# A change to a kernel

A Trainium2 kernel in Tile for eight cores. Each change is traced through the code before it is run; then its result is given, and at the end why.

## The inputs

From the reference program:

~~~python
D_MODEL = 1024
BATCH = 1
SEQ = 256
DEPTH = 1
MOBA_HEADS = 8
MOBA_HEAD_DIM = 64
MOBA_WIDTH = MOBA_HEADS * MOBA_HEAD_DIM
MOBA_BLOCK = 256
MOBA_TOPK = 3
MOBA_QCHUNK = 16
HGRN_HEADS = 4
HGRN_EXPAND = 128
HGRN_HEAD_DIM = 128
HGRN_WIDTH = HGRN_HEADS * HGRN_EXPAND
HGRN_CHUNK = 64
IN_SIZES = (MOBA_WIDTH, MOBA_WIDTH, MOBA_WIDTH,
            HGRN_WIDTH, HGRN_WIDTH, HGRN_WIDTH, HGRN_WIDTH,
            D_MODEL, D_MODEL)
IN_COLS = sum(IN_SIZES)
PEER_HEADS = 8
PEER_NKEYS = 128
PEER_EXPERTS = PEER_NKEYS * PEER_NKEYS
PEER_KEY_DIM = 128
PEER_HALF = PEER_KEY_DIM // 2
PEER_TOPK = 16
PEER_TOKEN_CHUNK = 512
DEEPNORM_ALPHA = (2.0 * DEPTH) ** 0.25
DEEPNORM_BETA = (8.0 * DEPTH) ** -0.25
LN_EPS = 1e-5
RMS_EPS = 1e-6
kernel_name = "hybrid_moba_hgrn2_peer_deepnorm_adaln"
F32 = jnp.float32
_drawn_inputs = setup_float32
def setup_float32(seed: int = 0) -> dict:
    key = jax.random.key(0)
    ks = jax.random.split(key, 20)
    D, L = D_MODEL, DEPTH
    n = jax.random.normal
    return {
        'x': n(ks[0], (BATCH, SEQ, D), F32),
        'c': n(ks[1], (BATCH, D), F32),
        'w_ada': n(ks[2], (L, D, 6 * D), F32) * (0.5 * D ** -0.5),
        'b_ada': n(ks[3], (L, 6 * D), F32) * 0.01,
        'w_in': n(ks[4], (L, D, IN_COLS), F32) * D ** -0.5,
        'w_branch_a': n(ks[5], (L, MOBA_WIDTH, D), F32) * (MOBA_WIDTH ** -0.5 * DEEPNORM_BETA),
        'w_branch_b': n(ks[6], (L, HGRN_WIDTH, D), F32) * (HGRN_WIDTH ** -0.5 * DEEPNORM_BETA),
        'w_out': n(ks[7], (L, D, D), F32) * (D ** -0.5 * DEEPNORM_BETA),
        'hgrn_lb': 1.0 + 0.1 * n(ks[8], (L + 1, HGRN_WIDTH), F32),
        'hgrn_norm_g': 1.0 + 0.01 * n(ks[9], (L, HGRN_WIDTH), F32),
        'ln1_g': 1.0 + 0.01 * n(ks[10], (L, D), F32),
        'ln1_b': 0.01 * n(ks[11], (L, D), F32),
        'peer_wq': n(ks[12], (L, D, PEER_HEADS * PEER_KEY_DIM), F32) * D ** -0.5,
        'peer_subkeys': n(ks[13], (L, PEER_HEADS, 2, PEER_NKEYS, PEER_HALF), F32) * PEER_HALF ** -0.5,
        'peer_u': n(ks[14], (L, PEER_EXPERTS, D), F32) * D ** -0.5,
        'peer_v': n(ks[15], (L, PEER_EXPERTS, D), F32) * DEEPNORM_BETA,
        'ln2_g': 1.0 + 0.01 * n(ks[16], (L, D), F32),
        'ln2_b': 0.01 * n(ks[17], (L, D), F32),
    }
def setup_float32(seed=0):
    import zlib
    import numpy as np
    out = dict(_drawn_inputs(seed))
    spreads = {}
    factors = {'b_ada': 5.304,
     'hgrn_lb': 23.841,
     'hgrn_norm_g': 200.0,
     'ln1_g': 66.909,
     'ln1_b': 66.349,
     'ln2_g': 194.414,
     'ln2_b': 188.271,
     'w_branch_a': 2.78}
    for name, (base, spread) in spreads.items():
        noise = np.random.default_rng([zlib.crc32(name.encode()), seed]).standard_normal(out[name].shape)
        drawn = base * np.exp(spread * noise) if base else spread * noise
        out[name] = __import__('jax').numpy.asarray(drawn.astype(out[name].dtype))
    for name, factor in factors.items():
        out[name] = (out[name] * factor).astype(out[name].dtype)
    return out
def setup_inputs():
    return {k: jnp.asarray(v).astype(jnp.bfloat16) for k, v in setup_float32(0).items()}
~~~

## The kernel

This version passes the check below. Parts that the changes do not touch are left out, as marked.

~~~python
import numpy as np
import ml_dtypes
import concourse.bass as bass
import concourse.tile as tile
from concourse import mybir
from concourse.kernels.custom_comms.mesh import (
    tile_mesh_allgather_device,
    tile_mesh_alltoall_device,
    tile_mesh_reducescatter_device,
)
ACT = mybir.ActivationFunctionType
OP = mybir.AluOpType
AX = mybir.AxisListType
BF = mybir.dt.bfloat16
F32 = mybir.dt.float32
U32 = mybir.dt.uint32
G = [list(range(8))]
ALPHA = 2.0 ** 0.25
NOSYNC = mybir.DependencyInfo(mybir.DependencyClass.NoSync, mybir.DependencyReason.DATA)
SYNC = mybir.DependencyInfo(mybir.DependencyClass.Sync, mybir.DependencyReason.DATA)
ALL = ("core_a", "core_b", "hbm")
SEGLEN = [16, 8, 5, 4, 3, 2, 2, 2] + [1] * 8
ENG = {mybir.EngineType.PE, mybir.EngineType.SP, mybir.EngineType.Activation, mybir.EngineType.DVE, mybir.EngineType.Pool}
GR = ((0, 16), (16, 8), (24, 8))
START = [int(v) for v in np.concatenate([[0], np.cumsum(SEGLEN)[:-1]])]
NC_ = sum(SEGLEN)
def input_shard_spec():
    return {
        "c": (None, ALL),
        "w_ada": (None, ALL, None),
        "w_branch_a": (None, None, ALL),
        "w_branch_b": (None, None, ALL),
        "w_out": (None, None, ALL),
        "hgrn_lb": (None, ("core_a", "core_b")),
        "hgrn_norm_g": (None, ALL),
        "peer_u": (None, ALL, None),
        "peer_v": (None, ALL, None),
    }
def _consts():
    c = np.zeros((128, 3, 128), np.float32)
    c[:, 0] = np.eye(128)
    c[:, 1] = np.arange(128)[None, :]
    s = np.arange(128)[:, None]
    t = np.arange(128)[None, :]
    c[:, 2] = ((s // 64) == (t // 64)) & (s <= t)
    d = np.zeros((128, 3, 16), np.float32)
    d[:, 0] = np.asarray(START)[None]
    d[:, 1] = np.asarray([0] + SEGLEN[:-1])[None]
    d[:, 2] = np.arange(16)[None]
    bias = np.zeros((8, 128, 384), np.float32)
    q = np.arange(128)[:, None]
    for h in range(8):
        sl = 2.0 ** -(h + 1)
# ... lines 54 to 60 left out
def kernel(tc, ins, outs):
    nc = tc.nc
    V, S, P, T = nc.vector, nc.scalar, nc.gpsimd, nc.tensor
    cst_np, bias_np, sel_np = _consts()
    sel_d = nc.inline_tensor(sel_np, name="sel_np")
    cst_d = nc.inline_tensor(cst_np, name="cst_np")
    bias_d = nc.inline_tensor(bias_np, name="bias_np")
    with tc.sbuf_pool(name="sb", bufs=1) as sb, \
            tc.sbuf_pool(name="us", bufs=6) as us, \
            tc.sbuf_pool(name="wk", bufs=2) as wk, \
            tc.psum_pool(name="pt", bufs=2) as pt, \
            tc.psum_pool(name="pm", bufs=2) as pm, \
            tc.psum_pool(name="pa", bufs=4) as pa, \
            tc.manual_schedule(engines=ENG):
        def st(name, shape, dt=F32, tag=None):
            return sb.tile(shape, dt, name=name, tag=tag or name)
        def tr():
            return pt.tile([128, 1024], BF, name="trp", tag="tr")
        def mm():
            return pm.tile([128, 512], F32, name="mmp", tag="mm")
        def acc():
            return pa.tile([128, 512], F32, name="accp", tag="acc")
        cT = st("cT", [128, 1], BF)
        nc.sync.dma_start(out=cT[:], in_=ins["c"][0:1, :].rearrange("a p -> p a"))
        wada = st("wada", [128, 6144], BF, "big12")
        S.dma_start(out=wada[:, 0:2048], in_=ins["w_ada"][0, :, 0:2048])
        xn = st("xn", [128, 2, 1024], BF)
        nc.sync.dma_start(out=xn[:], in_=ins["x"][0].rearrange("(a p) d -> p a d", p=128))
        cst = st("cst", [128, 432], BF)
        S.dma_start(out=cst[:], in_=cst_d[:, :])
        S.preload_act_table_set("natural_log_exp_and_others")
        pid = nc.sync.partition_id()
        ident = cst[:, 0:128]
        iota = cst[:, 128:256]
        hmask = cst[:, 256:384]
        k3c = cst[:, 384:432].rearrange("p (n a) -> p n a", n=3)
        ones = st("ones", [128, 128], BF)
        V.memset(ones[:], 1.0)
        prm = [st("prm%d" % i, [n, 128], BF) for i, n in enumerate((64, 32))]
        for t in prm:
            V.memset(t[:], 0.0)
# ... lines 102 to 107 left out
        rst = st("rst", [128, 256])
        V.memset(rst[:], 1.0)
        V.memset(rst[:].rearrange("p (n t) -> p n t", n=4)[:, :, 0:1], 0.0)
        bulk = []
        def dep(later, earlier):
            tc.add_manual_dep(later.ins, earlier.ins.name, SYNC, reason="load order")
        def bload(out, in_, depth=5):
            i = nc.sync.dma_start(out=out, in_=in_)
            if len(bulk) >= depth:
                dep(i, bulk[-depth])
            bulk.append(i)
            return i
        win = st("win", [128, 8, 960], BF, "big15")
        wsrc = ins["w_in"][0]
        def wload(col, off, n):
            bload(win[:, :, col:col + n], wsrc[:, bass.ds(off, n)].rearrange("(k p) n -> p k n", p=128))
# ... lines 124 to 127 left out
        def hload(kh, col, off, depth=4):
            bload(win[:, 4 * kh:4 * kh + 4, col:col + 128],
                  wsrc[512 * kh:512 * kh + 512, bass.ds(off, 128)].rearrange("(k p) n -> p k n", p=128), depth)
# ... lines 131 to 143 left out
        bias = st("bias", [128, 384], BF)
        bload(bias[:], bias_d[bass.ds(p128, 128), :])
        for i, nm in enumerate(("ln1_g", "ln1_b", "ln2_g", "ln2_b")):
# ... lines 147 to 149 left out
        wab = st("wab", [128, 8, 128], BF)
# ... lines 151 to 156 left out
        sel = st("sel", [128, 8])
        bload(sel[:], sel_d[bass.ds(p128, 128), :])
        wout = st("wout", [128, 8, 128], BF)
        bload(wout[:], ins["w_out"][0].rearrange("(k p) n -> p k n", p=128), 3)
        usrc = ins["peer_u"][0].rearrange("(l p) d -> p l d", p=128)
        uns = []
        def uload(l):
            un = us.tile([128, 1024], BF, name="un")
            bload(un[:], usrc[:, l, :], 3)
            uns.append(un)
        for l in range(8):
            uload(l)
        sk = st("sk", [128, 8, 128], BF)
        bload(sk[:], ins["peer_subkeys"][0].rearrange("h p n d -> n h p d"), 3)
        wq = st("wq", [128, 8, 1024], BF, "big16")
        wqsrc = ins["peer_wq"][0].rearrange("(k p) n -> p k n", p=128)
        for k in range(8):
            bload(wq[:, k, :], wqsrc[:, k, :], 3)
        for l in range(8, 16):
            uload(l)
        bload(wada[:, 5120:6144], ins["w_ada"][0, :, 5120:6144], 3)
        vt = st("vt", [128, 16, 1024], BF)
        vsrc = ins["peer_v"][0].rearrange("(l p) d -> p l d", p=128)
        for l in range(16):
            bload(vt[:, l, :], vsrc[:, l, :], 3)
        def sig(dst, ps):
            S.activation(dst, ps, ACT.Exp, scale=-1.0)
            S.activation(dst, dst, ACT.Ln, bias=1.0)
            S.activation(dst, dst, ACT.Exp, scale=-1.0)
        def warm(n):
            ps = mm()
            for _ in range(n):
                T.matmul(ps[:, 0:128], ones[:], ones[:], start=True, stop=True)
# ... lines 190 to 196 left out
        adaT = st("adaT", [128, 48])
        def ada_part(j0, j1, nm):
            n = j1 - j0
            ps = mm()
            for j in range(j0, j1):
                T.matmul(ps[:, 2 * (j - j0):2 * (j - j0) + 2], wada[:, 128 * j:128 * j + 128], chl[:], start=True, stop=True)
            part = st("adap" + nm, [128, n])
            V.tensor_reduce(part[:], ps[:, 0:2 * n].rearrange("p (j a) -> p j a", a=2), AX.X, OP.add)
            got = st("adag" + nm, [128, 8, n])
            tile_mesh_allgather_device(tc, got[:], part[:], "R p f -> S p R f", replica_groups=G, stream="ada" + nm)
            return got
        def ada_sum(got, j0, j1):
            V.tensor_reduce(adaT[:, j0:j1], got[:].rearrange("p s j -> p j s"), AX.X, OP.add)
        warm(20)
        got = ada_part(0, 16, "a")
        k3 = st("k3", [128, 3, 16, 16], BF)
        P.tensor_copy(k3[:], k3c.unsqueeze(3).to_broadcast([128, 3, 16, 16]))
        iotaE = st("iotaE", [128, 128, 8], BF)
        P.tensor_copy(iotaE[:], iota.unsqueeze(2).to_broadcast([128, 128, 8]))
        hT = st("hT", [128, 8, 256], BF)
        KS = ((0, 1, 2, 3), (4, 5, 6), (7,))
        tx = [tr(), tr(), None]
        warm(6)
        tx[2] = pm.tile([128, 256], BF, name="mmx", tag="mm")
# ... lines 221 to 225 left out
        ptv = pa.tile([128, 1024], BF, name="ptv", tag="acc")
# ... lines 227 to 239 left out
        lb = st("lb", [128, 3])
        V.tensor_tensor(lb[:, 0:1], prmT[:, 48:49], prmT[:, 49:50], OP.subtract)
        sig(lb[:, 0:1], lb[:, 0:1])
        V.tensor_scalar(lb[:, 1:2], lb[:, 0:1], -1.0, 1.0, OP.mult, OP.add)
        V.tensor_scalar(lb[:, 2:3], lb[:, 0:1], 1.0, None, OP.subtract)
        uth = [st("ut%d" % i, [128, 8, 8, 128], BF) for i in range(2)]
        def utr(l):
            t_ = tr()
            for k in range(8):
                T.transpose(t_[:, 128 * k:128 * k + 128], uns[l][:, 128 * k:128 * k + 128], ident)
            return t_
        def uev(l, t_, eng):
            dst = uth[l // 8][:, l % 8, :, :].rearrange("p k e -> p (k e)")
            if eng is V:
                V.tensor_copy(dst, t_[:])
            else:
                S.activation(dst, t_[:], ACT.Copy)
        KORD = (0, 4, 1, 5, 2, 3, 6, 7)
        def projT(ps, col, m):
            for k in KORD:
                T.matmul(ps, win[:, k, col:col + m], hT[:, k, :], start=(k == 0), stop=(k == 7))
        p_f = acc()
        projT(p_f[:, 0:256], 576, 128)
# ... lines 263 to 266 left out
        lf = st("lf", [128, 256])
        S.activation(lf[:], f[:], ACT.Ln, bias=lb[:, 0:1], scale=lb[:, 1:2])
        kk = st("kk", [128, 256])
# ... lines 270 to 272 left out
        qs_ = st("qs_", [128, 256])
        sig(qs_[:], p_q[:, 0:256])
        b3 = b[:].rearrange("p (n t) -> p n t", n=4)
        dl = st("dl", [128, 4, 64])
        V.tensor_tensor(dl[:], b3[:, :, 63:64].to_broadcast([128, 4, 64]), b3, OP.subtract)
        dr = st("dr", [128, 4, 64])
        V.tensor_tensor(dr[:], b3, b3[:, :, 32:33].to_broadcast([128, 4, 64]), OP.subtract)
        drf = dr[:].rearrange("p n t -> p (n t)")
        e1 = st("e1", [128, 256])
        e2 = st("e2", [128, 256])
        e3 = st("e3", [128, 256])
        e4 = st("e4", [128, 256])
        qd = st("qd", [128, 256], BF)
# ... lines 286 to 343 left out
        am = wk.tile([128, 2, 128], BF, name="am")
# ... lines 345 to 358 left out
        sga = st("sga", [128, 256])
        sgb = st("sgb", [128, 256])
# ... lines 361 to 391 left out
        yall = st("yall", [128, 8, 256], BF)
# ... lines 393 to 412 left out
        mix = st("mix", [128, 256], BF)
        V.tensor_tensor(mix[:], sga[:], sgb[:], OP.add)
        mall = st("mall", [128, 8, 256], BF, "xn")
        tile_mesh_allgather_device(tc, mall[:], mix[:], "R p f -> S p R f", replica_groups=G)
        ada_sum(got, 16, 40)
        V.tensor_tensor(adaT[:, 16:40], adaT[:, 16:40], prmT[:, 16:40], OP.add)
        gt1 = st("gt1", [128, 9])
        V.tensor_tensor(gt1[:, 0:8], adaT[:, 16:24], sel[:], OP.mult)
        V.tensor_reduce(gt1[:, 8:9], gt1[:, 0:8], AX.X, OP.add)
        LN1G, LN1B, LN2G, LN2B = (prmT[:, 52 + 8 * i:60 + 8 * i] for i in range(4))
        gm = st("gm", [128, 8])
        bm = st("bm", [128, 8])
        V.tensor_scalar(adaT[:, 32:40], adaT[:, 32:40], 1.0, None, OP.add)
        V.tensor_tensor(gm[:], LN1G, adaT[:, 32:40], OP.mult)
        V.tensor_tensor(bm[:], LN1B, adaT[:, 32:40], OP.mult)
        V.tensor_tensor(bm[:], bm[:], adaT[:, 24:32], OP.add)
        for l in range(4):
            uev(l, utr(l), (S, V)[l % 2])
        p_out = acc()
        for k in range(8):
            T.matmul(p_out[:, 0:256], wout[:, k, :], mall[:, k, :], start=(k == 0), stop=(k == 7))
        osend = st("osend", [128, 8, 32], F32, "e1")
        V.scalar_tensor_tensor(osend[:].rearrange("p r t -> p (r t)"), p_out[:, 0:256], gt1[:, 8:9], xoT[:], OP.mult, OP.add)
        orecv = st("orecv", [128, 8, 32], F32, "e2")
        tile_mesh_alltoall_device(tc, orecv[:], osend[:], replica_groups=G)
        for l in range(4, 7):
            uev(l, utr(l), (S, V)[l % 2])
        def bc(ap8, n=32):
            return ap8.unsqueeze(2).to_broadcast([128, 8, n])
        def ln_stats(r, nm, n):
            sq = st("sq" + nm, [128, 8, n], F32, {"1": "e4"}.get(nm))
            S.activation(sq[:], r, ACT.Square)
            red = st("red" + nm, [128, 2, n])
            V.tensor_reduce(red[:, 0], r.rearrange("p k t -> p t k"), AX.X, OP.add)
            V.tensor_reduce(red[:, 1], sq[:].rearrange("p k t -> p t k"), AX.X, OP.add)
            return red
        def ln_apply(r, red, nm, n, gain):
# ... lines 450 to 453 left out
            S.activation(var[:], ps[:, 0:n], ACT.Square)
            V.tensor_tensor(var[:], ps[:, n:2 * n], var[:], OP.subtract)
            S.activation(var[:], var[:], ACT.Ln, bias=eps_l[:])
            S.activation(var[:], var[:], ACT.Exp, scale=-0.5)
            z = st("z" + nm, [128, 8, n], F32, {"1": "dr"}.get(nm))
            V.tensor_tensor(z[:], r, mu, OP.subtract)
            zg = st("zg" + nm, [128, 8, n], F32, {"1": "dl"}.get(nm))
            V.tensor_tensor(zg[:], z[:], bc(gain, n), OP.mult)
            rb = var[:].unsqueeze(1).to_broadcast([128, 8, n])
            V.tensor_tensor(zg[:], zg[:], rb, OP.mult)
            return z, zg, rb
        r2 = orecv
        red1 = ln_stats(r2[:], "1", 32)
        z1, h2, rb1 = ln_apply(r2[:], red1, "1", 32, gm[:])
        h2hi = st("h2hi", [128, 8, 32], BF)
        V.tensor_tensor(h2hi[:], h2[:], bc(bm[:]), OP.add)
        h2a = st("h2a", [128, 8, 256], BF, "hT")
        tile_mesh_allgather_device(tc, h2a[:], h2hi[:].rearrange("p k t -> p (k t)"), "R p f -> S p R f", replica_groups=G)
        x1 = st("x1", [128, 8, 32], F32, "b")
        P.tensor_tensor(x1[:], z1[:], rb1, OP.mult)
        P.tensor_tensor(x1[:], x1[:], bc(LN1G), OP.mult)
        P.tensor_tensor(x1[:], x1[:], bc(LN1B), OP.add)
        skT = st("skT", [128, 8, 128], BF)
        t_ = tr()
        for h in range(8):
            T.transpose(t_[:, 128 * h:128 * h + 128], sk[:, h, :], ident)
        S.activation(skT[:].rearrange("p h n -> p (h n)"), t_[:], ACT.Copy)
        uev(7, utr(7), S)
        warm(8)
        p_q2 = acc()
        for k in range(8):
            for h in range(8):
# ... lines 486 to 492 left out
        s12 = st("s12", [128, 2, 2, 128])
        for p in range(2):
            ps = mm()
            for h in range(8):
                for a in range(2):
                    T.matmul(ps[32 * (h % 4):32 * (h % 4) + 32, 128 * (h // 4):128 * (h // 4) + 128],
                             qhl[64 * p:64 * p + 64, a, h, :], skT[64 * p:64 * p + 64, h, :],
                             start=(a == 0), stop=(a == 1), tile_position=(64 * p, 32 * (h % 4)))
            S.activation(s12[:, p].rearrange("p g n -> p (g n)"), ps[:, 0:256], ACT.Copy)
        ga_ = st("gelu", [128, 2, 16, 8, 16], BF, "big15")
        def mm1(l2):
            ps = acc()
            for l in range(2):
                for k in range(8):
                    T.matmul(ps[:, 256 * l:256 * l + 256].rearrange("p (s t) -> p s t", s=8), uth[l2 // 4][:, (2 * l2 + l) % 8, k, :],
                             h2a[:].rearrange("p s (k t) -> p s k t", k=8)[:, :, k, :], start=(k == 0), stop=(k == 7))
            return ps
        def gelu(l2, ps):
            for l in range(2):
                S.activation(ga_[:, :, 2 * l2 + l].rearrange("p h s t -> p s h t"),
                             ps[:, 256 * l:256 * l + 256].rearrange("p (s h t) -> p s h t", s=8, h=2), ACT.Gelu)
        m1 = [None] * 8
        uev(8, utr(8), S)
        m1[0] = mm1(0)
        for l in (9, 10):
            uev(l, utr(l), S)
        m1[1] = mm1(1)
        v16 = st("v16", [128, 2, 2, 16])
        i16 = st("i16", [128, 2, 2, 16], U32)
        def top16(val, idx, src, n):
            V.max(val[:, 0:8], src)
            V.max_index(idx[:, 0:8], val[:, 0:8], src)
            tmp = wk.tile([128, n], F32, name="mr%d" % n)
            V.match_replace(tmp[:], val[:, 0:8], src, -3e38)
            V.max(val[:, 8:16], tmp[:])
            V.max_index(idx[:, 8:16], val[:, 8:16], tmp[:])
        for p in range(2):
            for g in range(2):
                top16(v16[:, p, g], i16[:, p, g], s12[:, p, g], 128)
        if16 = st("if16", [128, 2, 2, 16])
        V.tensor_copy(if16[:], i16[:])
        dif = st("dif", [128, 2, 16])
        V.tensor_copy(dif[:, :, 0:1], if16[:, 0, :, 0:1])
        V.tensor_tensor(dif[:, :, 1:16], if16[:, 0, :, 1:16], if16[:, 0, :, 0:15], OP.subtract)
        difE = st("difE", [128, 2, 16, 16], BF, "sga")
        i2E = st("i2E", [128, 2, 16, 16], BF, "sgb")
        S.activation(i2E[:], if16[:, 1].unsqueeze(3).to_broadcast([128, 2, 16, 16]), ACT.Copy)
        S.activation(difE[:], dif[:].unsqueeze(3).to_broadcast([128, 2, 16, 16]), ACT.Copy)
        for l in (11, 12):
            uev(l, utr(l), S)
        m1[2] = mm1(2)
        ut13 = utr(13)
        ut14 = utr(14)
        m1[3] = mm1(3)
        cand = st("cand", [128, 2, NC_])
        for a0, cnt, ln in ((0, 1, 16), (1, 1, 8), (2, 1, 5), (3, 1, 4), (4, 1, 3), (5, 3, 2), (8, 8, 1)):
            o = cand[:, :, START[a0]:START[a0] + cnt * ln].rearrange("p g (a b) -> p g a b", b=ln)
            V.tensor_tensor(o, v16[:, 0, :, a0:a0 + cnt].unsqueeze(3).to_broadcast([128, 2, cnt, ln]),
                            v16[:, 1, :, 0:ln].unsqueeze(2).to_broadcast([128, 2, cnt, ln]), OP.add)
        best = st("best", [128, 2, 16])
        pos = st("pos", [128, 2, 16], U32)
        for g in range(2):
            top16(best[:, g], pos[:, g], cand[:, g], NC_)
        posb = st("posb", [128, 2, 16], BF)
        V.tensor_copy(posb[:], pos[:])
        ge = st("ge", [128, 2, 16])
        zs = st("zs", [128, 2])
        V.tensor_tensor(ge[:], best[:], best[:, :, 0:1].to_broadcast([128, 2, 16]), OP.subtract)
        S.activation(ge[:], ge[:], ACT.Exp)
        S.preload_act_table_set("gelu_and_others")
        posf = st("posf", [128, 2, 16])
        V.tensor_copy(posf[:], pos[:])
        jrow = st("jrow", [128, 3, 2, 16])
        msk = st("msk", [128, 2, 16, 16], BF, "lf")
        prd = st("prd", [128, 2, 16, 16], BF, "kk")
        prd2 = st("prd2", [128, 2, 16, 16], BF, "f")
        bst = st("bst", [128, 2, 16])
        bsb = st("bsb", [128, 2, 16], BF)
        sh = [128, 2, 16, 16]
        def kb(ap):
            return ap.unsqueeze(2).to_broadcast(sh)
        def tb(i):
            return k3[:, i].unsqueeze(1).to_broadcast(sh)
        def asum(out, p):
            V.tensor_reduce(out, p[:].rearrange("p g a k -> p g k a"), AX.X, OP.add)
        V.tensor_tensor(msk[:], kb(posb[:]), tb(0), OP.is_ge)
        V.tensor_tensor(prd[:], msk[:], tb(1), OP.mult)
        V.tensor_tensor(prd2[:], msk[:], difE[:], OP.mult)
        asum(bst[:], prd)
        V.tensor_tensor(bsb[:], posf[:], bst[:], OP.subtract)
        asum(jrow[:, 0], prd2)
        V.tensor_tensor(prd[:], kb(bsb[:]), tb(2), OP.is_equal)
        V.tensor_reduce(zs[:], ge[:], AX.X, OP.add)
        V.tensor_tensor(prd[:], prd[:], i2E[:], OP.mult)
        V.reciprocal(zs[:], zs[:])
        asum(jrow[:, 1], prd)
        V.tensor_tensor(jrow[:, 2], ge[:], zs[:].unsqueeze(2).to_broadcast([128, 2, 16]), OP.mult)
        jT = st("jT", [128, 3, 32])
        V.transpose(jT[:].rearrange("p n t -> p (n t)"), jrow[:].rearrange("p n g k -> p (n g k)"))
        jb = st("jb", [128, 3, 32], BF)
        V.tensor_copy(jb[:], jT[:])
        gelu(0, m1[0])
        uev(13, ut13, S)
        gelu(1, m1[1])
        uev(14, ut14, S)
        ut15 = utr(15)
        m1[4] = mm1(4)
        got = ada_part(40, 48, "c")
        gelu(2, m1[2])
        uev(15, ut15, S)
        gelu(3, m1[3])
        m1[5] = mm1(5)
        gelu(4, m1[4])
        gelu(5, m1[5])
        grecv = []
        for gi_, (g0, gn) in enumerate(GR):
            gsend = st("gsend%d" % gi_, [128, 8, 16, gn], BF, ("big12", "gs1", "gs2")[gi_])
            for q in range(gn // 8):
                t0 = g0 + 8 * q
                o1 = wk.tile([128, 128, 8], BF, name="o1")
                o2 = wk.tile([128, 128, 8], BF, name="o2")
                def jr(n):
                    return jb[:, n, t0:t0 + 8].unsqueeze(1).to_broadcast([128, 128, 8])
                V.tensor_tensor(o1[:], iotaE[:], jr(0), OP.is_equal)
                V.tensor_tensor(o2[:], iotaE[:], jr(1), OP.is_equal)
                V.tensor_tensor(o2[:], o2[:], jr(2), OP.mult)
                for q4 in range(2):
                    ps = mm()
                    for t in range(4):
                        T.matmul(ps[:, 128 * t:128 * t + 128], o2[:, :, 4 * q4 + t], o1[:, :, 4 * q4 + t], start=True, stop=True)
                    c0 = 8 * q + 4 * q4
                    S.activation(gsend[:, :, :, c0:c0 + 4].rearrange("p r l t -> p t (r l)"),
                                 ps[:].rearrange("p (t i) -> p t i", t=4), ACT.Copy)
            gr = st("grecv%d" % gi_, [128, 8, 16 * gn], BF, ("yall", "xn", "gr2")[gi_])
            tile_mesh_alltoall_device(tc, gr[:], gsend[:].rearrange("p r l t -> p r (l t)"), replica_groups=G)
            grecv.append(gr)
            if gi_ < 2:
                m1[6 + gi_] = mm1(6 + gi_)
                gelu(6 + gi_, m1[6 + gi_])
        S.preload_act_table_set("natural_log_exp_and_others")
        ada_sum(got, 40, 48)
        V.tensor_tensor(adaT[:, 40:48], adaT[:, 40:48], prmT[:, 40:48], OP.add)
        wt = []
        for gi_, (g0, gn) in enumerate(GR):
# ... lines 637 to 645 left out
        def m2(g, l0, l1):
            n8 = 8 * GR[g.i][1]
            for l in range(l0, l1):
                for j in range(8):
                    T.matmul(g.ys[j // 4][:, n8 * (j % 4):n8 * (j % 4) + n8], vt[:, l, 128 * j:128 * j + 128],
                             wt[g.i][:, l].rearrange("p s t -> p (s t)"), start=(l == 0 and j % 4 == 0), stop=(l == 15 and j % 4 == 3))
        def exchange(g):
            gn = GR[g.i][1]
            ysend = st("ysend%d" % g.i, [128, 8, 8, gn], BF, ("xo", "wab", "wout")[g.i])
            for j4 in range(2):
                dst = ysend[:, :, 4 * j4:4 * j4 + 4, :].rearrange("p r j t -> p j r t")
                src = g.ys[j4][:, 0:32 * gn].rearrange("p (j r t) -> p j r t", j=4, r=8)
                if j4:
                    V.tensor_copy(dst, src)
                else:
                    S.activation(dst, src, ACT.Copy)
            g.yr = st("yr%d" % g.i, [128, 8, 8 * gn], BF, ("skT", "gs1", "gs2")[g.i])
            tile_mesh_alltoall_device(tc, g.yr[:], ysend[:].rearrange("p r j t -> p r (j t)"), replica_groups=G, stream="y")
        def resid(g):
            g0, gn = GR[g.i]
            ps = mm()
            for s in range(8):
                T.matmul(ps[:, 0:8 * gn], ident, g.yr[:, s, :], start=(s == 0), stop=(s == 7))
            yf = st("yf%d" % g.i, [128, 8, gn])
            g.r3 = st("r3%d" % g.i, [128, 8, gn])
            V.tensor_tensor(yf[:], ps[:, 0:8 * gn].rearrange("p (j t) -> p j t", j=8), bc(adaT[:, 40:48], gn), OP.mult)
            V.scalar_tensor_tensor(g.r3[:], x1[:, :, g0:g0 + gn], ALPHA, yf[:], OP.mult, OP.add)
            g.red = ln_stats(g.r3[:], "2%d" % g.i, gn)
        def norm(g):
            g0, gn = GR[g.i]
            _, z2, _ = ln_apply(g.r3[:], g.red, "2%d" % g.i, gn, LN2G)
            g.zo = st("zo%d" % g.i, [128, 8, gn], BF)
            V.tensor_tensor(g.zo[:], z2[:], bc(LN2B, gn), OP.add)
        def store(g):
            g0, gn = GR[g.i]
            zt = (tr(), tr())
            for k in range(8):
                T.transpose(zt[k // 4][0:gn, 128 * (k % 4):128 * (k % 4) + 128], g.zo[:, k, :], ident)
            on = st("on%d" % g.i, [gn, 1024], BF, ("sk", "osq", "bias")[g.i])
            V.tensor_copy(on[:, 0:512], zt[0][0:gn, 0:512])
            S.activation(on[:, 512:1024], zt[1][0:gn, 0:512], ACT.Copy)
            og = st("og%d" % g.i, [gn, 8, 1024], BF, ("big16", "ut0", "ut1")[g.i])
            tile_mesh_allgather_device(tc, og[:], on[:], "R p f -> S p R f", replica_groups=G, stream="o")
            nc.sync.dma_start(out=outs[0][0].rearrange("(r t) d -> t r d", t=32)[g0:g0 + gn], in_=og[:])
# ... lines 690 to 719 left out
~~~

## The check

Each version is built for the chip and then run in the instruction-level simulator with its race detector on. The run must end, and the outputs must be finite and agree with the reference within bounds. A version can fail by a data race, a semaphore race, a deadlock, NaN or inf, wrong values, a read of memory that it has not written, or a refusal by the build. The simulator fills memory that was never written with NaN and refuses most reads of bytes that still belong to an earlier tile. Tile gives a tile its slot at its first write; tiles of one tag take their slots in the order in which the code first writes them, while other ready work may be reordered; a deadlock over slots is found when the kernel is built.

## Change 1, to the kernel above

~~~diff
--- before.py
+++ after.py
@@ -19,11 +19,11 @@
 NOSYNC = mybir.DependencyInfo(mybir.DependencyClass.NoSync, mybir.DependencyReason.DATA)
 SYNC = mybir.DependencyInfo(mybir.DependencyClass.Sync, mybir.DependencyReason.DATA)
 ALL = ("core_a", "core_b", "hbm")
-SEGLEN = [16, 8, 5, 4, 3, 2, 2, 2] + [1] * 8
+SEGS = ((0, 1, 16), (1, 1, 8), (2, 2, 5), (4, 4, 3), (8, 8, 1))
 ENG = {mybir.EngineType.PE, mybir.EngineType.SP, mybir.EngineType.Activation, mybir.EngineType.DVE, mybir.EngineType.Pool}
 GR = ((0, 16), (16, 8), (24, 8))
-START = [int(v) for v in np.concatenate([[0], np.cumsum(SEGLEN)[:-1]])]
-NC_ = sum(SEGLEN)
+START = [int(v) for v in np.cumsum([0] + [c * n for _, c, n in SEGS])]
+NC_ = START[-1]
 def input_shard_spec():
     return {
         "c": (None, ALL),
@@ -43,10 +43,8 @@
     s = np.arange(128)[:, None]
     t = np.arange(128)[None, :]
     c[:, 2] = ((s // 64) == (t // 64)) & (s <= t)
-    d = np.zeros((128, 3, 16), np.float32)
-    d[:, 0] = np.asarray(START)[None]
-    d[:, 1] = np.asarray([0] + SEGLEN[:-1])[None]
-    d[:, 2] = np.arange(16)[None]
+    d = np.zeros((128, 8, 8), np.float32)
+    d[:] = (np.arange(128)[:, None] // 16 == np.arange(8)[None])[:, :, None]
     bias = np.zeros((8, 128, 384), np.float32)
     q = np.arange(128)[:, None]
     for h in range(8):
@@ -66,7 +64,7 @@
     cst_d = nc.inline_tensor(cst_np, name="cst_np")
     bias_d = nc.inline_tensor(bias_np, name="bias_np")
     with tc.sbuf_pool(name="sb", bufs=1) as sb, \
-            tc.sbuf_pool(name="us", bufs=6) as us, \
+            tc.sbuf_pool(name="us", bufs=3) as us, \
             tc.sbuf_pool(name="wk", bufs=2) as wk, \
             tc.psum_pool(name="pt", bufs=2) as pt, \
             tc.psum_pool(name="pm", bufs=2) as pm, \
@@ -86,14 +84,14 @@
         S.dma_start(out=wada[:, 0:2048], in_=ins["w_ada"][0, :, 0:2048])
         xn = st("xn", [128, 2, 1024], BF)
         nc.sync.dma_start(out=xn[:], in_=ins["x"][0].rearrange("(a p) d -> p a d", p=128))
-        cst = st("cst", [128, 432], BF)
+        cst = st("cst", [128, 448], BF)
         S.dma_start(out=cst[:], in_=cst_d[:, :])
         S.preload_act_table_set("natural_log_exp_and_others")
         pid = nc.sync.partition_id()
         ident = cst[:, 0:128]
         iota = cst[:, 128:256]
         hmask = cst[:, 256:384]
-        k3c = cst[:, 384:432].rearrange("p (n a) -> p n a", n=3)
+        hbm = cst[:, 384:448].rearrange("p (h t) -> p h t", h=8)
         ones = st("ones", [128, 128], BF)
         V.memset(ones[:], 1.0)
         prm = [st("prm%d" % i, [n, 128], BF) for i, n in enumerate((64, 32))]
@@ -158,22 +156,23 @@
         bload(sel[:], sel_d[bass.ds(p128, 128), :])
         wout = st("wout", [128, 8, 128], BF)
         bload(wout[:], ins["w_out"][0].rearrange("(k p) n -> p k n", p=128), 3)
-        usrc = ins["peer_u"][0].rearrange("(l p) d -> p l d", p=128)
+        usrc = ins["peer_u"][0].rearrange("(l e) (q d) -> q e l d", e=32, q=4)
         uns = []
-        def uload(l):
-            un = us.tile([128, 1024], BF, name="un")
-            bload(un[:], usrc[:, l, :], 3)
+        def uload(i):
+            un = us.tile([128, 8, 256], BF, name="un")
+            for q in range(4):
+                bload(un[32 * q:32 * q + 32], usrc[q][:, 8 * i:8 * i + 8, :], 4)
             uns.append(un)
-        for l in range(8):
-            uload(l)
+        for i in range(3):
+            uload(i)
         sk = st("sk", [128, 8, 128], BF)
         bload(sk[:], ins["peer_subkeys"][0].rearrange("h p n d -> n h p d"), 3)
         wq = st("wq", [128, 8, 1024], BF, "big16")
         wqsrc = ins["peer_wq"][0].rearrange("(k p) n -> p k n", p=128)
         for k in range(8):
             bload(wq[:, k, :], wqsrc[:, k, :], 3)
-        for l in range(8, 16):
-            uload(l)
+        for i in range(3, 8):
+            uload(i)
         bload(wada[:, 5120:6144], ins["w_ada"][0, :, 5120:6144], 3)
         vt = st("vt", [128, 16, 1024], BF)
         vsrc = ins["peer_v"][0].rearrange("(l p) d -> p l d", p=128)
@@ -209,8 +208,6 @@
             V.tensor_reduce(adaT[:, j0:j1], got[:].rearrange("p s j -> p j s"), AX.X, OP.add)
         warm(20)
         got = ada_part(0, 16, "a")
-        k3 = st("k3", [128, 3, 16, 16], BF)
-        P.tensor_copy(k3[:], k3c.unsqueeze(3).to_broadcast([128, 3, 16, 16]))
         iotaE = st("iotaE", [128, 128, 8], BF)
         P.tensor_copy(iotaE[:], iota.unsqueeze(2).to_broadcast([128, 128, 8]))
         hT = st("hT", [128, 8, 256], BF)
@@ -242,18 +239,10 @@
         sig(lb[:, 0:1], lb[:, 0:1])
         V.tensor_scalar(lb[:, 1:2], lb[:, 0:1], -1.0, 1.0, OP.mult, OP.add)
         V.tensor_scalar(lb[:, 2:3], lb[:, 0:1], 1.0, None, OP.subtract)
-        uth = [st("ut%d" % i, [128, 8, 8, 128], BF) for i in range(2)]
+        uth = [st("ut%d" % i, [128, 8, 4, 256], BF) for i in range(2)]
         def utr(l):
-            t_ = tr()
-            for k in range(8):
-                T.transpose(t_[:, 128 * k:128 * k + 128], uns[l][:, 128 * k:128 * k + 128], ident)
-            return t_
-        def uev(l, t_, eng):
-            dst = uth[l // 8][:, l % 8, :, :].rearrange("p k e -> p (k e)")
-            if eng is V:
-                V.tensor_copy(dst, t_[:])
-            else:
-                S.activation(dst, t_[:], ACT.Copy)
+            V.transpose(uth[l // 8][:, l % 8].bitcast(F32).rearrange("p c (b e) -> p b c e", b=4),
+                        uns[l // 2][:, 4 * (l % 2):4 * (l % 2) + 4].bitcast(F32).rearrange("p b (c d) -> p b c d", c=4))
         KORD = (0, 4, 1, 5, 2, 3, 6, 7)
         def projT(ps, col, m):
             for k in KORD:
@@ -414,6 +403,8 @@
         V.tensor_tensor(mix[:], sga[:], sgb[:], OP.add)
         mall = st("mall", [128, 8, 256], BF, "xn")
         tile_mesh_allgather_device(tc, mall[:], mix[:], "R p f -> S p R f", replica_groups=G)
+        for l in range(4):
+            utr(l)
         ada_sum(got, 16, 40)
         V.tensor_tensor(adaT[:, 16:40], adaT[:, 16:40], prmT[:, 16:40], OP.add)
         gt1 = st("gt1", [128, 9])
@@ -426,8 +417,6 @@
         V.tensor_tensor(gm[:], LN1G, adaT[:, 32:40], OP.mult)
         V.tensor_tensor(bm[:], LN1B, adaT[:, 32:40], OP.mult)
         V.tensor_tensor(bm[:], bm[:], adaT[:, 24:32], OP.add)
-        for l in range(4):
-            uev(l, utr(l), (S, V)[l % 2])
         p_out = acc()
         for k in range(8):
             T.matmul(p_out[:, 0:256], wout[:, k, :], mall[:, k, :], start=(k == 0), stop=(k == 7))
@@ -435,12 +424,13 @@
         V.scalar_tensor_tensor(osend[:].rearrange("p r t -> p (r t)"), p_out[:, 0:256], gt1[:, 8:9], xoT[:], OP.mult, OP.add)
         orecv = st("orecv", [128, 8, 32], F32, "e2")
         tile_mesh_alltoall_device(tc, orecv[:], osend[:], replica_groups=G)
-        for l in range(4, 7):
-            uev(l, utr(l), (S, V)[l % 2])
+        for l in range(4, 6):
+            utr(l)
         def bc(ap8, n=32):
             return ap8.unsqueeze(2).to_broadcast([128, 8, n])
+        LT = ({"1": "e4", "20": "f", "21": "sga"}, {"1": "dr", "20": "kk", "21": "sgb"}, {"1": "dl", "20": "lf", "21": "dl"})
         def ln_stats(r, nm, n):
-            sq = st("sq" + nm, [128, 8, n], F32, {"1": "e4"}.get(nm))
+            sq = st("sq" + nm, [128, 8, n], F32, LT[0].get(nm))
             S.activation(sq[:], r, ACT.Square)
             red = st("red" + nm, [128, 2, n])
             V.tensor_reduce(red[:, 0], r.rearrange("p k t -> p t k"), AX.X, OP.add)
@@ -455,9 +445,9 @@
             V.tensor_tensor(var[:], ps[:, n:2 * n], var[:], OP.subtract)
             S.activation(var[:], var[:], ACT.Ln, bias=eps_l[:])
             S.activation(var[:], var[:], ACT.Exp, scale=-0.5)
-            z = st("z" + nm, [128, 8, n], F32, {"1": "dr"}.get(nm))
+            z = st("z" + nm, [128, 8, n], F32, LT[1].get(nm))
             V.tensor_tensor(z[:], r, mu, OP.subtract)
-            zg = st("zg" + nm, [128, 8, n], F32, {"1": "dl"}.get(nm))
+            zg = st("zg" + nm, [128, 8, n], F32, LT[2].get(nm))
             V.tensor_tensor(zg[:], z[:], bc(gain, n), OP.mult)
             rb = var[:].unsqueeze(1).to_broadcast([128, 8, n])
             V.tensor_tensor(zg[:], zg[:], rb, OP.mult)
@@ -468,18 +458,27 @@
         h2hi = st("h2hi", [128, 8, 32], BF)
         V.tensor_tensor(h2hi[:], h2[:], bc(bm[:]), OP.add)
         h2a = st("h2a", [128, 8, 256], BF, "hT")
-        tile_mesh_allgather_device(tc, h2a[:], h2hi[:].rearrange("p k t -> p (k t)"), "R p f -> S p R f", replica_groups=G)
+        ps = mm()
+        psv = ps[:, 0:256].rearrange("p (v u a t) -> p v u a t", v=2, u=2, a=2)
+        for u in range(2):
+            for a in range(2):
+                for q in range(4):
+                    T.matmul(psv[32 * q:32 * q + 32, :, u, a, :], ident[:, bass.ds(64 * u + a, 32, step=2)],
+                             h2hi[:, 2 * q:2 * q + 2, :], start=True, stop=True, tile_position=(0, 32 * q))
+        h2p = st("h2p", [128, 256], BF, "qd")
+        S.activation(h2p[:], ps[:, 0:256], ACT.Copy)
+        tile_mesh_allgather_device(tc, h2a[:], h2p[:], "R p f -> S p R f", replica_groups=G)
         x1 = st("x1", [128, 8, 32], F32, "b")
         P.tensor_tensor(x1[:], z1[:], rb1, OP.mult)
         P.tensor_tensor(x1[:], x1[:], bc(LN1G), OP.mult)
         P.tensor_tensor(x1[:], x1[:], bc(LN1B), OP.add)
+        Mt = st("Mt", [128, 16, 2, 16], BF)
+        P.memset(Mt[:], 0.0)
         skT = st("skT", [128, 8, 128], BF)
         t_ = tr()
         for h in range(8):
             T.transpose(t_[:, 128 * h:128 * h + 128], sk[:, h, :], ident)
         S.activation(skT[:].rearrange("p h n -> p (h n)"), t_[:], ACT.Copy)
-        uev(7, utr(7), S)
-        warm(8)
         p_q2 = acc()
         for k in range(8):
             for h in range(8):
@@ -499,12 +498,13 @@
                              qhl[64 * p:64 * p + 64, a, h, :], skT[64 * p:64 * p + 64, h, :],
                              start=(a == 0), stop=(a == 1), tile_position=(64 * p, 32 * (h % 4)))
             S.activation(s12[:, p].rearrange("p g n -> p (g n)"), ps[:, 0:256], ACT.Copy)
+        MMX = {0: 5, 8: 6, 24: 7}
         ga_ = st("gelu", [128, 2, 16, 8, 16], BF, "big15")
         def mm1(l2):
             ps = acc()
             for l in range(2):
                 for k in range(8):
-                    T.matmul(ps[:, 256 * l:256 * l + 256].rearrange("p (s t) -> p s t", s=8), uth[l2 // 4][:, (2 * l2 + l) % 8, k, :],
+                    T.matmul(ps[:, 256 * l:256 * l + 256].rearrange("p (s t) -> p s t", s=8), uth[l2 // 4][:, (2 * l2 + l) % 8, k // 2, bass.ds(k % 2, 128, step=2)],
                              h2a[:].rearrange("p s (k t) -> p s k t", k=8)[:, :, k, :], start=(k == 0), stop=(k == 7))
             return ps
         def gelu(l2, ps):
@@ -512,123 +512,111 @@
                 S.activation(ga_[:, :, 2 * l2 + l].rearrange("p h s t -> p s h t"),
                              ps[:, 256 * l:256 * l + 256].rearrange("p (s h t) -> p s h t", s=8, h=2), ACT.Gelu)
         m1 = [None] * 8
-        uev(8, utr(8), S)
-        m1[0] = mm1(0)
-        for l in (9, 10):
-            uev(l, utr(l), S)
-        m1[1] = mm1(1)
         v16 = st("v16", [128, 2, 2, 16])
         i16 = st("i16", [128, 2, 2, 16], U32)
+        def chains(*c):
+            for ops in zip(*c):
+                for f_ in ops:
+                    f_()
         def top16(val, idx, src, n):
-            V.max(val[:, 0:8], src)
-            V.max_index(idx[:, 0:8], val[:, 0:8], src)
             tmp = wk.tile([128, n], F32, name="mr%d" % n)
-            V.match_replace(tmp[:], val[:, 0:8], src, -3e38)
-            V.max(val[:, 8:16], tmp[:])
-            V.max_index(idx[:, 8:16], val[:, 8:16], tmp[:])
+            return [lambda: V.max(val[:, 0:8], src),
+                    lambda: V.match_replace(tmp[:], val[:, 0:8], src, -3e38),
+                    lambda: V.max_index(idx[:, 0:8], val[:, 0:8], src),
+                    lambda: V.max(val[:, 8:16], tmp[:]),
+                    lambda: V.max_index(idx[:, 8:16], val[:, 8:16], tmp[:])]
         for p in range(2):
-            for g in range(2):
-                top16(v16[:, p, g], i16[:, p, g], s12[:, p, g], 128)
+            chains(*[top16(v16[:, p, g], i16[:, p, g], s12[:, p, g], 128) for g in range(2)])
+        m1[0] = mm1(0)
+        m1[1] = mm1(1)
+        m1[2] = mm1(2)
+        cand = st("cand", [128, 2, NC_])
+        best = st("best", [128, 2, 16])
+        cd2 = st("cd2", [128, 2, NC_])
+        cd3 = st("cd3", [128, 2, NC_])
+        for i, (a0, cnt, ln) in enumerate(SEGS):
+            o = cand[:, :, START[i]:START[i + 1]].rearrange("p g (a b) -> p g a b", b=ln)
+            V.tensor_tensor(o, v16[:, 0, :, a0:a0 + cnt].unsqueeze(3).to_broadcast([128, 2, cnt, ln]),
+                            v16[:, 1, :, 0:ln].unsqueeze(2).to_broadcast([128, 2, cnt, ln]), OP.add)
         if16 = st("if16", [128, 2, 2, 16])
         V.tensor_copy(if16[:], i16[:])
-        dif = st("dif", [128, 2, 16])
-        V.tensor_copy(dif[:, :, 0:1], if16[:, 0, :, 0:1])
-        V.tensor_tensor(dif[:, :, 1:16], if16[:, 0, :, 1:16], if16[:, 0, :, 0:15], OP.subtract)
-        difE = st("difE", [128, 2, 16, 16], BF, "sga")
-        i2E = st("i2E", [128, 2, 16, 16], BF, "sgb")
-        S.activation(i2E[:], if16[:, 1].unsqueeze(3).to_broadcast([128, 2, 16, 16]), ACT.Copy)
-        S.activation(difE[:], dif[:].unsqueeze(3).to_broadcast([128, 2, 16, 16]), ACT.Copy)
-        for l in (11, 12):
-            uev(l, utr(l), S)
-        m1[2] = mm1(2)
-        ut13 = utr(13)
-        ut14 = utr(14)
+        def sel16(g):
+            return [lambda: V.max(best[:, g, 0:8], cand[:, g]),
+                    lambda: V.match_replace(cd2[:, g], best[:, g, 0:8], cand[:, g], -3e38),
+                    lambda: V.max(best[:, g, 8:16], cd2[:, g]),
+                    lambda: V.match_replace(cd3[:, g], best[:, g, 8:16], cd2[:, g], -3e38)]
+        chains(sel16(0), sel16(1))
+        iT = st("iT", [128, 2, 32])
+        V.transpose(iT[:].rearrange("p n t -> p (n t)"), if16[:].rearrange("p n g k -> p (n g k)"))
+        nb = st("nb", [128, 2])
+        zs = st("zs", [128, 2])
+        V.tensor_scalar(nb[:], best[:, :, 0], -1.0, None, OP.mult)
+        ib = st("ib", [128, 2, 32], BF)
+        V.tensor_copy(ib[:], iT[:])
+        ge = st("ge", [128, 2, NC_])
+        eb = st("eb", [128, 2, 16])
+        for g in range(2):
+            S.activation(eb[:, g], best[:, g], ACT.Exp, bias=nb[:, g:g + 1], accum_out=zs[:, g:g + 1])
+        for g in range(2):
+            S.activation(ge[:, g], cand[:, g], ACT.Exp, bias=nb[:, g:g + 1])
+        S.preload_act_table_set("gelu_and_others")
+        for l in (6, 7):
+            utr(l)
+        V.reciprocal(zs[:], zs[:])
+        V.scalar_tensor_tensor(ge[:], cd3[:], -2e38, ge[:], OP.is_lt, OP.mult)
+        for i, (a0, cnt, ln) in enumerate(SEGS):
+            def rg(t):
+                return t[:, :, START[i]:START[i + 1]].rearrange("p g (a b) -> p g a b", b=ln)
+            V.tensor_tensor(Mt[:, 0:ln, :, a0:a0 + cnt].rearrange("p b g a -> p g a b"), rg(ge),
+                            zs[:].unsqueeze(2).unsqueeze(3).to_broadcast([128, 2, cnt, ln]), OP.mult)
+        MT = st("MT", [128, 16, 32], BF, "rst")
+        V.transpose(MT[:].rearrange("p b t -> p (b t)"), Mt[:].rearrange("p b g a -> p (b g a)"))
+        for l in (8, 9):
+            utr(l)
         m1[3] = mm1(3)
-        cand = st("cand", [128, 2, NC_])
-        for a0, cnt, ln in ((0, 1, 16), (1, 1, 8), (2, 1, 5), (3, 1, 4), (4, 1, 3), (5, 3, 2), (8, 8, 1)):
-            o = cand[:, :, START[a0]:START[a0] + cnt * ln].rearrange("p g (a b) -> p g a b", b=ln)
-            V.tensor_tensor(o, v16[:, 0, :, a0:a0 + cnt].unsqueeze(3).to_broadcast([128, 2, cnt, ln]),
-                            v16[:, 1, :, 0:ln].unsqueeze(2).to_broadcast([128, 2, cnt, ln]), OP.add)
-        best = st("best", [128, 2, 16])
-        pos = st("pos", [128, 2, 16], U32)
-        for g in range(2):
-            top16(best[:, g], pos[:, g], cand[:, g], NC_)
-        posb = st("posb", [128, 2, 16], BF)
-        V.tensor_copy(posb[:], pos[:])
-        ge = st("ge", [128, 2, 16])
-        zs = st("zs", [128, 2])
-        V.tensor_tensor(ge[:], best[:], best[:, :, 0:1].to_broadcast([128, 2, 16]), OP.subtract)
-        S.activation(ge[:], ge[:], ACT.Exp)
-        S.preload_act_table_set("gelu_and_others")
-        posf = st("posf", [128, 2, 16])
-        V.tensor_copy(posf[:], pos[:])
-        jrow = st("jrow", [128, 3, 2, 16])
-        msk = st("msk", [128, 2, 16, 16], BF, "lf")
-        prd = st("prd", [128, 2, 16, 16], BF, "kk")
-        prd2 = st("prd2", [128, 2, 16, 16], BF, "f")
-        bst = st("bst", [128, 2, 16])
-        bsb = st("bsb", [128, 2, 16], BF)
-        sh = [128, 2, 16, 16]
-        def kb(ap):
-            return ap.unsqueeze(2).to_broadcast(sh)
-        def tb(i):
-            return k3[:, i].unsqueeze(1).to_broadcast(sh)
-        def asum(out, p):
-            V.tensor_reduce(out, p[:].rearrange("p g a k -> p g k a"), AX.X, OP.add)
-        V.tensor_tensor(msk[:], kb(posb[:]), tb(0), OP.is_ge)
-        V.tensor_tensor(prd[:], msk[:], tb(1), OP.mult)
-        V.tensor_tensor(prd2[:], msk[:], difE[:], OP.mult)
-        asum(bst[:], prd)
-        V.tensor_tensor(bsb[:], posf[:], bst[:], OP.subtract)
-        asum(jrow[:, 0], prd2)
-        V.tensor_tensor(prd[:], kb(bsb[:]), tb(2), OP.is_equal)
-        V.tensor_reduce(zs[:], ge[:], AX.X, OP.add)
-        V.tensor_tensor(prd[:], prd[:], i2E[:], OP.mult)
-        V.reciprocal(zs[:], zs[:])
-        asum(jrow[:, 1], prd)
-        V.tensor_tensor(jrow[:, 2], ge[:], zs[:].unsqueeze(2).to_broadcast([128, 2, 16]), OP.mult)
-        jT = st("jT", [128, 3, 32])
-        V.transpose(jT[:].rearrange("p n t -> p (n t)"), jrow[:].rearrange("p n g k -> p (n g k)"))
-        jb = st("jb", [128, 3, 32], BF)
-        V.tensor_copy(jb[:], jT[:])
-        gelu(0, m1[0])
-        uev(13, ut13, S)
-        gelu(1, m1[1])
-        uev(14, ut14, S)
-        ut15 = utr(15)
+        for i in range(4):
+            gelu(i, m1[i])
         m1[4] = mm1(4)
         got = ada_part(40, 48, "c")
-        gelu(2, m1[2])
-        uev(15, ut15, S)
-        gelu(3, m1[3])
-        m1[5] = mm1(5)
         gelu(4, m1[4])
-        gelu(5, m1[5])
         grecv = []
+        UT = {0: (10, 11), 1: (12, 13), 2: (14, 15)}
         for gi_, (g0, gn) in enumerate(GR):
             gsend = st("gsend%d" % gi_, [128, 8, 16, gn], BF, ("big12", "gs1", "gs2")[gi_])
             for q in range(gn // 8):
                 t0 = g0 + 8 * q
                 o1 = wk.tile([128, 128, 8], BF, name="o1")
                 o2 = wk.tile([128, 128, 8], BF, name="o2")
+                o3 = wk.tile([128, 8, 16, 8], BF, name="o3")
                 def jr(n):
-                    return jb[:, n, t0:t0 + 8].unsqueeze(1).to_broadcast([128, 128, 8])
+                    return ib[:, n, t0:t0 + 8].unsqueeze(1).to_broadcast([128, 128, 8])
                 V.tensor_tensor(o1[:], iotaE[:], jr(0), OP.is_equal)
+                V.tensor_tensor(o3[:], MT[:, :, t0:t0 + 8].unsqueeze(1).to_broadcast([128, 8, 16, 8]),
+                                hbm.unsqueeze(2).to_broadcast([128, 8, 16, 8]), OP.mult)
                 V.tensor_tensor(o2[:], iotaE[:], jr(1), OP.is_equal)
-                V.tensor_tensor(o2[:], o2[:], jr(2), OP.mult)
+                for l in UT.get(t0 // 8, ()):
+                    utr(l)
+                o3f = o3[:].rearrange("p h b t -> p (h b) t")
+                xs = [None, None]
+                for q4 in range(2):
+                    px = pt.tile([128, 512], F32, name="trx", tag="tr")
+                    for t in range(4):
+                        T.matmul(px[:, 128 * t:128 * t + 128], o3f[:, :, 4 * q4 + t], o1[:, :, 4 * q4 + t], start=True, stop=True)
+                    xs[q4] = wk.tile([128, 512], BF, name="xs")
+                    S.activation(xs[q4][:], px[:], ACT.Copy)
+                if t0 in MMX:
+                    m1[MMX[t0]] = mm1(MMX[t0])
+                    gelu(MMX[t0], m1[MMX[t0]])
                 for q4 in range(2):
                     ps = mm()
                     for t in range(4):
-                        T.matmul(ps[:, 128 * t:128 * t + 128], o2[:, :, 4 * q4 + t], o1[:, :, 4 * q4 + t], start=True, stop=True)
+                        T.matmul(ps[:, 128 * t:128 * t + 128], o2[:, :, 4 * q4 + t], xs[q4][:, 128 * t:128 * t + 128], start=True, stop=True)
                     c0 = 8 * q + 4 * q4
                     S.activation(gsend[:, :, :, c0:c0 + 4].rearrange("p r l t -> p t (r l)"),
                                  ps[:].rearrange("p (t i) -> p t i", t=4), ACT.Copy)
             gr = st("grecv%d" % gi_, [128, 8, 16 * gn], BF, ("yall", "xn", "gr2")[gi_])
             tile_mesh_alltoall_device(tc, gr[:], gsend[:].rearrange("p r l t -> p r (l t)"), replica_groups=G)
             grecv.append(gr)
-            if gi_ < 2:
-                m1[6 + gi_] = mm1(6 + gi_)
-                gelu(6 + gi_, m1[6 + gi_])
         S.preload_act_table_set("natural_log_exp_and_others")
         ada_sum(got, 40, 48)
         V.tensor_tensor(adaT[:, 40:48], adaT[:, 40:48], prmT[:, 40:48], OP.add)
@@ -651,7 +639,7 @@
                              wt[g.i][:, l].rearrange("p s t -> p (s t)"), start=(l == 0 and j % 4 == 0), stop=(l == 15 and j % 4 == 3))
         def exchange(g):
             gn = GR[g.i][1]
-            ysend = st("ysend%d" % g.i, [128, 8, 8, gn], BF, ("xo", "wab", "wout")[g.i])
+            ysend = st("ysend%d" % g.i, [128, 8, 8, gn], BF, ("yall", "wab", "wout")[g.i])
             for j4 in range(2):
                 dst = ysend[:, :, 4 * j4:4 * j4 + 4, :].rearrange("p r j t -> p j r t")
                 src = g.ys[j4][:, 0:32 * gn].rearrange("p (j r t) -> p j r t", j=4, r=8)
@@ -666,8 +654,8 @@
             ps = mm()
             for s in range(8):
                 T.matmul(ps[:, 0:8 * gn], ident, g.yr[:, s, :], start=(s == 0), stop=(s == 7))
-            yf = st("yf%d" % g.i, [128, 8, gn])
-            g.r3 = st("r3%d" % g.i, [128, 8, gn])
+            yf = st("yf%d" % g.i, [128, 8, gn], F32, ("e3", "dr", None)[g.i])
+            g.r3 = st("r3%d" % g.i, [128, 8, gn], F32, ("qs_", "e1", None)[g.i])
             V.tensor_tensor(yf[:], ps[:, 0:8 * gn].rearrange("p (j t) -> p j t", j=8), bc(adaT[:, 40:48], gn), OP.mult)
             V.scalar_tensor_tensor(g.r3[:], x1[:, :, g0:g0 + gn], ALPHA, yf[:], OP.mult, OP.add)
             g.red = ln_stats(g.r3[:], "2%d" % g.i, gn)
~~~

### Trace

1. The hunks, in order:
   - `SEGS`, `START`, `NC_` replace `SEGLEN`. The `d` constant becomes `[128,8,8]` and `cst` grows to 448 columns.
   - `us` drops to 3 slots of `[128,8,256]`, each loaded by four 32-partition DMAs.
   - `k3` is removed. `utr` becomes a `V.transpose` of 4-byte pairs from `un` to `uth`; `uev` is removed.
   - `utr` calls move. `LT` puts late LayerNorm tiles on old tags.
   - `h2hi` is permuted through PSUM tag `mm` into `h2p` (tag `qd`) before the gather. `Mt` is zeroed on Pool.
   - `mm1` reads weights at step 2.
   - The top-16 work is interleaved; the second selection uses `cd2`, `cd3`. `Mt` is transposed to `MT` (tag `rst`).
   - The group loop builds `o3`, `trx` (tag `tr`), `xs`, and runs two matmul stages. `mm1(5..7)` move into it.
   - `ysend0` moves to tag `yall`; `yf`, `r3` get old tags.

2. Candidate list. Counts are 16, 8, 10, 12, 8, so `START` is 0,16,24,34,46,54 and `NC_` is 54. Is any needed pair lost? A rank pair can be in the top 16 only if (a+1)(b+1) is at most 16. For a=4 that allows b<3, for a=7 b<2, for a=8 b<1. The segments allow 3, 3 and 1: a superset. Each `rg` and `cand` slice has cnt*ln columns, so shapes agree.

3. Constants. 384 + 8*8 = 448, matching `cst` and `cst[:, 384:448]`. The packing lines of `_consts` are left out, so they are not judged.

4. Transposed weights. `usrc[q]` is `[32 e, 64 l, 256 d]`; `un[32*q:32*q+32]` gets 8 blocks, so partition 32q+e holds expert e, dims 256q..256q+255. `utr(l)` takes four blocks: as F32, input is `[128,b4,c4,d32]`, output is viewed `p b c e`, also `[128,4,4,32]`. A 32x32 block transpose puts pair 32c+d of quarter q on partition 32q+d, at column 32b+e. In bf16, `uth[.., c, 2*(32b+e)+a]` holds dim 256q+64c+2d+a. Tile l=15 uses `uns[7]`, blocks 4..7: in range. The Trainium skill describes the Vector transpose as independent 32x32 blocks within the SBUF lanes, which is exactly this use. Could the pairing alter bits? An fp32 move keeps normal numbers; a pair becomes NaN only if its upper bf16 has an all-ones exponent, which weights of size about 1/32 do not.

5. Does `h2a` match that order? `mm1` at k reads c=k//2, a=k%2. The needed dim 256q+64c+2d+a is column 2q+c//2 of `h2hi`, partition 64(c%2)+2d+a. The matmul picks `ident[:, bass.ds(64 * u + a, 32, step=2)]`, so row d is partition 64u+2d+a, with `h2hi[:, 2*q:2*q+2, :]` giving v. Output column order (v,u,a,t) gives k=4v+2u+a. First case k=0,q=0,d=0: dim 0. Middle k=5 (v=1,u=0,a=1), q=1: column 3, partition 1, dim 385 = 256+128+1. Last k=7,q=3,d=31: 768+192+62+1=1023. Largest column index 64+1+62=127. The three agree.

6. Does `start=True` sixteen times in one bank destroy anything? Each matmul is a complete group; the skill's PSUM page says the flag clears bits, not data, so other columns survive. The four column tiles write different quadrants from row tile 0, all 128 rows. Only ACT reads afterward, across engines through Tile's semaphores.

7. Selection. `chains` runs `V.max`, then `match_replace`, then `max_index` on unchanged `src`; closures hold each call's own `tmp`. For candidates, `cd3` carries -3e38 at all 16 selected places; `is_lt -2e38` yields 1 there, times `ge`. `zs` is the fp32 `accum_out` sum over the 16 of `best` with the same bias `nb`, so weights normalise. Exponents are at most 0: no overflow. Exp runs before the Gelu table preload.

8. `Mt`. Is any part read unwritten? `P.memset(Mt[:], 0.0)` covers the whole tile, then five segment writes follow. Columns per b are (g,a)=32 wide, so each 32-block transposes to partition 32(h%4)+16g+a, column t. `iT` uses the same partition order for both indices. `hbm` is partition//16, the same head numbering h'.

9. Two stages. X[(h' b), i1] sums `o3` over a: `o3` is MT[(h',a),b,t] masked by head. Row 16h'+b matches `o2`'s partition (h',b). Second product gives [i2,i1], the layout the old single product left in `gsend`. Distinct indices within a head mean one term per X entry, so bf16 `xs` costs only rounding already present. Operands have three free dims, like the removed `msk` operations. `trx` is 512*4 = 2048 bytes, one bank.

10. Can the slot waits form a cycle? SP order: un0-2, sk, wq, un3..un7, wada tail, vt. un3 waits `utr(1)`, un4 `utr(3)`, un5 `utr(5)`, all needing only un0-2. un6 waits `utr(7)`, on V after selection, needing wq and sk, which precede it on SP. un7 waits `utr(9)`, needing un4. The wada tail waits behind un7, and `ada_part(40,48,"c")` comes after `utr(9)` in V order. `utr(10..15)` need un5-7, already released. No edge points back.

11. `acc`: four slots. m1[0..3] live together after `p_out`, `p_q2` drain; m1[4] follows gelu(0..3). m1[5] at t0=0 needs tiles 10,11, transposed just above; m1[6] at t0=8 needs 12,13; m1[7] at t0=24 needs 14,15, done at t0=16. `tr` and `xs`: two each per q, both drained by ACT before the next q's writes. gelu(5..7) precede the table switch back.

12. Reused tags. `yall`: `grecv0` then `ysend0`. `ysend0` is written from `g.ys`, which needs `wt[0]`; the building lines are left out, but the order of writes is forward. `f,kk,lf,sga,sgb,dl,dr,e1,e3,qs_` hold 1024 bytes; the new occupants are 512 or 256. `z1` in `dr` is last read by the x1 chain, before `yf1`. `x1` stays in `b`, not reused. `rst`: `MT` 1024 bytes equals 256*4.

13. Space. `us` stays 12288. Added: `o3` 4096, `xs` 2048, `Mt` 1024, `cd2`+`cd3` 864, `ge`/`cand` growth 336, iT, ib, eb, nb 520, cst 32: 8920. Removed: `k3` 1536, old `mr50` 400, `mr54` not used, small index tiles about 1600, retagged tiles 1536+2304, `ysend0` off its own tag `xo` 2048. Net about -0.5 KB; left-out tiles prevent a total.

14. Weighing. No step reached a failure. The riskiest access is the strided F32-view transpose with the matching step-2 weight read; it closes on the `psv` matmul whose dims agree in step 5. Remaining doubt: builder acceptance of the four-dim transpose, and space. Forecast: passes.

Verdict before the run: it passes the check (chance of passing: 80 in 100).

### Result

The version passed the check.

## Why change 1 passed

A near version read memory that it had not written, or went out of bounds:

~~~text
concourse.bass_interp.WorkerFailure: Worker process crashed during simulation: 1 (exit code 1), 2 (exit code 1), 3 (exit code 1), 4 (exit code 1), 5 (exit code 1), 6 (exit code 1), 7 (exit code 1), 8 (exit code 1)
Worker 1 raised ValueError: un_173: access pattern [[32768, 4], [256, 128], [1, 256]] at element offset 0, with 2-byte elements, spans bytes [0, 65536) of each partition, counted from the tensor's first byte there, but the tensor's bytes there are [0, 2048). On trn2 a run past the end does not wrap into the next partition: it lands on whatever is allocated after the tensor in the same one. Keep the access inside the tensor, or allocate one tensor that covers the whole range
[cut]
~~~

From that version to this one (the hunks that bear on the fault; 8 others are left out):

~~~diff
--- before.py
+++ after.py
@@ -157,14 +157,13 @@
         wout = st("wout", [128, 8, 128], BF)
         bload(wout[:], ins["w_out"][0].rearrange("(k p) n -> p k n", p=128), 3)
-        usrc = ins["peer_u"][0].rearrange("(l e b) (q d) -> l q (e b) d", b=4, e=32, q=4)
+        usrc = ins["peer_u"][0].rearrange("(l e) (q d) -> q e l d", e=32, q=4)
         uns = []
-        def uload(l):
-            un = us.tile([128, 4, 256], BF, name="un")
-            i = nc.sync.dma_start(out=un[:].rearrange("(q e) b d -> q (e b) d", q=4), in_=usrc[l])
-            dep(i, bulk[-3])
-            bulk.append(i)
+        def uload(i):
+            un = us.tile([128, 8, 256], BF, name="un")
+            for q in range(4):
+                bload(un[32 * q:32 * q + 32], usrc[q][:, 8 * i:8 * i + 8, :], 4)
             uns.append(un)
-        for l in range(8):
-            uload(l)
+        for i in range(3):
+            uload(i)
         sk = st("sk", [128, 8, 128], BF)
         bload(sk[:], ins["peer_subkeys"][0].rearrange("h p n d -> n h p d"), 3)
@@ -243,6 +242,6 @@
         uth = [st("ut%d" % i, [128, 8, 4, 256], BF) for i in range(2)]
         def utr(l):
-            V.transpose(uth[l // 8][:, l % 8].bitcast(F32).rearrange("p c (e b) -> p b c e", b=4),
-                        uns[l][:].bitcast(F32).rearrange("p b (c d) -> p b c d", c=4))
+            V.transpose(uth[l // 8][:, l % 8].bitcast(F32).rearrange("p c (b e) -> p b c e", b=4),
+                        uns[l // 2][:, 4 * (l % 2):4 * (l % 2) + 4].bitcast(F32).rearrange("p b (c d) -> p b c d", c=4))
         KORD = (0, 4, 1, 5, 2, 3, 6, 7)
         def projT(ps, col, m):
~~~

The load of `peer_u` could break most easily: it spreads the four 256-wide quarters of each row over four groups of 32 partitions.

The near version did it in one DMA, `out=un[:].rearrange("(q e) b d -> q (e b) d", q=4)`. Dim 0 then steps 32 rows of 1024 elements, which is the printed `[32768, 4]`. The partition index e is merged with b into the second dim, `[256, 128]`. That dim steps along one partition's row: 128*256 elements at 2 bytes are 65536 bytes, while the tile has 4*256*2 = 2048 there. The message prints exactly these two spans and gives the rule: a run past the end does not wrap into the next partition. The Trainium skill's DMA page says the same of an SBUF-side pattern.

This version issues four DMAs, `bload(un[32 * q:32 * q + 32], usrc[q][:, 8 * i:8 * i + 8, :], 4)`. Dim 0 of each destination is 32 partitions, one row apart, and 8*256 elements fill the 4096-byte row exactly.

The expert order changed with it, from `(l e b)` to `(l e)`, and `utr` followed: its output view went from `p c (e b)` to `p c (b e)`, so column 32b+e still holds the right expert.

On a chip. No chip run of this version is shown, and a pass in the simulator leaves that open.

The trace in hindsight. Step 4 decided it: it placed the four 32-partition loads and followed the transpose to column 32b+e. It never tested the destination against the rule that partitions come from dim 0, and step 14 named the transpose as the riskiest access.

False in step 11: "`tr` and `xs`: two each per q, both drained by ACT". ACT writes `xs`; the second-stage `T.matmul` reads it. False in step 1: "`mm1(5..7)` move into it". `m1[6]` and `m1[7]` were already in the group loop; only `m1[5]` moved in.

The byte counts listed in step 13 recount correctly.

The pass settles step 14's doubts, space and the four-dim transpose. Steps 3 and 12 touched left-out lines: `_consts` packing and the building of `wt`.

To carry over. When a DMA into SBUF is re-laid so that one tensor axis spreads over partition groups, check that each destination pattern takes its partitions from dim 0 alone and that its later dims fit the tile's row in bytes. Then check that the reader's index order follows the new order.
